# A change to a kernel

A Trainium2 kernel in Tile for eight cores. Each change is traced through the code before it is run; then its result is given, and at the end why.

## The inputs

From the reference program:

~~~python
D_MODEL = 1024
BATCH = 1
SEQ = 512
DEPTH = 2
GRID_W = 64
CTX_LEN = 256
N_MIXERS = 2
N_HEADS = 8
KV_HEADS = 2
GROUP = N_HEADS // KV_HEADS
HEAD_DIM = D_MODEL // N_HEADS
Q_DIM = N_HEADS * HEAD_DIM
KV_DIM = KV_HEADS * HEAD_DIM
AXIS_DIM = HEAD_DIM // 2
AXIS_PAIRS = AXIS_DIM // 2
ROPE_THETA = 10000.0
Q_BLOCK = 128
ATTN_SCALE = 1.0 / math.sqrt(HEAD_DIM)
POOL_WINDOWS = (2, 4, 8, 16)
POOL_GROUPS = len(POOL_WINDOWS)
POOL_CH = D_MODEL // POOL_GROUPS
D_FF = 2816
CONV_W = 3
N_MOD = 6
EPS = 1e-6
kernel_name = "hybrid_attn_pool_convffn_diffusion_trunk"
_drawn_inputs = setup_float32
def setup_float32(seed: int = 0) -> dict:
    key = jax.random.key(0)
    ks = jax.random.split(key, 32)
    f32 = jnp.float32
    n_attn = (DEPTH + N_MIXERS - 1) // N_MIXERS
    n_pool = DEPTH // N_MIXERS
    nrm = lambda k, shape, s: jax.random.normal(k, shape, f32) * s
    gain = lambda k, shape: 1.0 + 0.05 * jax.random.normal(k, shape, f32)
    return {
        "x": nrm(ks[0], (BATCH, SEQ, D_MODEL), 1.0),
        "c": nrm(ks[1], (BATCH, D_MODEL), 1.0),
        "ctx": nrm(ks[2], (BATCH, CTX_LEN, D_MODEL), 1.0),
        "c_ctx": nrm(ks[3], (D_MODEL,), 1.0),
        "w_mod": nrm(ks[4], (DEPTH, D_MODEL, N_MOD * D_MODEL), 0.5 * D_MODEL ** -0.5),
        "b_mod": nrm(ks[5], (DEPTH, N_MOD * D_MODEL), 0.02),
        "g_pre_mix": gain(ks[6], (DEPTH, D_MODEL)),
        "g_post_mix": gain(ks[7], (DEPTH, D_MODEL)),
        "g_pre_ffn": gain(ks[8], (DEPTH, D_MODEL)),
        "g_post_ffn": gain(ks[9], (DEPTH, D_MODEL)),
        "w_qkv": nrm(ks[10], (n_attn, D_MODEL, Q_DIM + 2 * KV_DIM), D_MODEL ** -0.5),
        "g_q": gain(ks[11], (n_attn, HEAD_DIM)),
        "g_k": gain(ks[12], (n_attn, HEAD_DIM)),
        "w_o": nrm(ks[13], (n_attn, Q_DIM, D_MODEL), Q_DIM ** -0.5),
        "w_pool": nrm(ks[14], (n_pool, POOL_GROUPS, POOL_CH, POOL_CH), POOL_CH ** -0.5),
        "b_pool": nrm(ks[15], (n_pool, POOL_GROUPS, POOL_CH), 0.02),
        "pool_scale": gain(ks[16], (n_pool, D_MODEL)),
        "w_up": nrm(ks[17], (DEPTH, D_MODEL, 2 * D_FF), D_MODEL ** -0.5),
        "conv_w": nrm(ks[18], (DEPTH, CONV_W, D_FF), CONV_W ** -0.5),
        "conv_b": nrm(ks[19], (DEPTH, D_FF), 0.02),
        "w_down": nrm(ks[20], (DEPTH, D_FF, D_MODEL), D_FF ** -0.5),
    }
def setup_float32(seed=0):
    import zlib
    import numpy as np
    out = dict(_drawn_inputs(seed))
    spreads = {}
    factors = {'g_pre_mix': 3.556,
     'g_post_mix': 2.795,
     'g_post_ffn': 2.804,
     'g_q': 8.0,
     'g_k': 8.0,
     'b_pool': 8.0,
     'pool_scale': 4.211,
     'conv_b': 8.0}
    for name, (base, spread) in spreads.items():
        noise = np.random.default_rng([zlib.crc32(name.encode()), seed]).standard_normal(out[name].shape)
        drawn = base * np.exp(spread * noise) if base else spread * noise
        out[name] = __import__('jax').numpy.asarray(drawn.astype(out[name].dtype))
    for name, factor in factors.items():
        out[name] = (out[name] * factor).astype(out[name].dtype)
    return out
def setup_inputs():
    return {k: jnp.asarray(v).astype(jnp.bfloat16) for k, v in setup_float32(0).items()}
~~~

## The kernel

This version passes the check below.

~~~python
import math
import ml_dtypes
import numpy as np
import concourse.bass as bass
from concourse import mybir
from concourse.libnrt import get_dma_mask_from_physical, logical_to_physical_core_id
A = mybir.ActivationFunctionType
O = mybir.AluOpType
X = mybir.AxisListType
BF = mybir.dt.bfloat16
F16 = mybir.dt.float16
F32 = mybir.dt.float32
ALL = ("core_a", "core_b", "hbm")
RG = [list(range(8))]
EPS = 1e-6
SCALE = 1.0 / math.sqrt(128.0)
INFLIGHT = 4
WARM_A, WARM_B, WARM_C = 6, 5, 3
FFM = [(0, 128), (128, 128), (256, 96)]
def input_shard_spec():
    return {
        "x": (None, ALL, None),
        "ctx": (None, ALL, None),
        "c": (None, ALL),
        "c_ctx": (ALL,),
        "w_mod": (None, ALL, None),
        "conv_w": (None, None, ALL),
        "conv_b": (None, ALL),
    }
def _tables():
    inv = 10000.0 ** (-np.arange(32, dtype=np.float64) / 32)
    t = np.arange(512)
    ang = np.stack([(t // 64)[:, None] * inv, (t % 64)[:, None] * inv], axis=1)
    cos, sin = np.cos(ang), np.sin(ang)
    C = np.stack([cos, cos], axis=2).reshape(512, 128)
    S = np.stack([-sin, sin], axis=2).reshape(512, 128)
    rope = np.zeros((8, 128, 2, 96), np.float32)
    rope[:, :, 0, 64:] = 1.0
    for r in range(8):
        rope[r, :, 0, :64] = C[r * 64:(r + 1) * 64].T
        rope[r, :, 1, :64] = S[r * 64:(r + 1) * 64].T
    own = np.zeros((8, 128, 2, 4, 64), np.float32)
    halo = np.zeros((8, 128, 4, 64), np.float32)
    for r in range(8):
        for g, w in enumerate((2, 4, 8, 16)):
            for u in range(64):
                tt = r * 64 + u
                lo, hi = max(0, tt - w // 2), min(512, tt + w - w // 2)
                for s in range(lo, hi):
                    v = 1.0 / (hi - lo) - (1.0 if s == tt else 0.0)
                    rs, us = s // 64, s % 64
                    if rs == r:
                        own[r, us, 0, g, u] = v
                        own[r, 64 + us, 1, g, u] = v
                    elif us < 8:
                        halo[r, rs * 8 + us, g, u] = v
                    else:
                        halo[r, 64 + rs * 8 + us - 56, g, u] = v
    band = np.concatenate([own.reshape(8, 128, 512), halo.reshape(8, 128, 256)], axis=2)
    return rope, band.astype(np.float16)
def _consts16():
    ident = np.eye(128)
    perm = np.zeros((128, 128))
    for d in range(128):
        perm[d ^ 32, d] = 1.0
    p = np.arange(128)
    comb = (p[:, None] % 64 == p[None, :] % 64) / 1024.0
    combc = (p[:, None] % 32 == p[None, :] % 32) / 1024.0
    return np.concatenate([ident, perm, comb, combc], axis=1).astype(np.float16)
def kernel(tc, ins, outs):
    nc = tc.nc
    out = outs[0]
    V, S, G, T, SP = nc.vector, nc.scalar, nc.gpsimd, nc.tensor, nc.sync
    rope_np, band_np = _tables()
    rope_d = nc.inline_tensor(rope_np, name="rope_tab")
    band_d = nc.inline_tensor(band_np, name="band_tab")
    c16_d = nc.inline_tensor(_consts16(), name="c16_tab")
    pid = SP.partition_id()
    SYNC = mybir.DependencyInfo(mybir.DependencyClass.Sync, mybir.DependencyReason.DATA)
    with (
        tc.sbuf_pool(name="sb", bufs=1) as sb,
        tc.sbuf_pool(name="wk", bufs=1) as wk,
        tc.psum_pool(name="pp", bufs=1) as pp,
        tc.manual_schedule(),
    ):
        def bank(name):
            return pp.tile([128, 512], F32, name=name, tag="b", bufs=8)
        recent = []
        gates = []
        def gate(i):
            gates.append(i)
        def wload(dst, src):
            i = SP.dma_start(out=dst, in_=src)
            if len(recent) >= INFLIGHT:
                tc.add_manual_dep(i.ins, recent[-INFLIGHT].ins.name, SYNC, reason="bounded prefetch")
            while gates:
                tc.add_manual_dep(i.ins, gates.pop().ins.name, SYNC, reason="after the exchange")
            recent.append(i)
        cc = sb.tile([128, 2], BF, name="cc")
        S.dma_start(out=cc[:, 0:1], in_=ins["c"].rearrange("o p -> p o"))
        S.preload_act_table_set("natural_log_exp_and_others")
        eps = sb.tile([128, 1], F32, name="eps")
        V.memset(eps[:], EPS)
        zero = sb.tile([128, 1], F32, name="zero")
        V.memset(zero[:], 0.0)
        onesb = sb.tile([128, 128], BF, name="onesb")
        V.memset(onesb[:], 1.0)
        mean = sb.tile([128, 128], BF, name="mean")
        V.memset(mean[:], 1.0 / 128)
        warm = sb.tile([128, 512], BF, name="warm")
        V.memset(warm[:], 0.0)
        def warmup(n, b=None):
            b = bank("pw") if b is None else b
            for _ in range(n):
                T.matmul(b[:], warm[:, 0:128], warm[:], start=True, stop=True)
        xf = sb.tile([128, 512], BF, name="xf")
        cf = sb.tile([64, 512], BF, name="cf")
        wm0 = sb.tile([128, 6144], BF, name="wm0", tag="wm")
        c16 = sb.tile([128, 4, 128], F16, name="c16")
        SP.dma_start(out=cc[:, 1:2], in_=ins["c_ctx"][:].unsqueeze(1))
        wload(wm0[:, 0:1024], ins["w_mod"][0, :, 0:1024])
        wload(wm0[:, 1024:2048], ins["w_mod"][0, :, 1024:2048])
        S.dma_start(out=xf[0:64, :], in_=ins["x"][0, :, 0:512])
        SP.dma_start(out=xf[64:128, :], in_=ins["x"][0, :, 512:1024])
        S.dma_start(out=c16[:], in_=c16_d[:, :].rearrange("p (k f) -> p k f", k=4))
        SP.dma_start(out=cf[0:32, :], in_=ins["ctx"][0, :, 0:512])
        S.dma_start(out=cf[32:64, :], in_=ins["ctx"][0, :, 512:1024])
        pa = sb.tile([114, 128], BF, name="pa")
        pb = sb.tile([56, 128], BF, name="pb")
        cv = sb.tile([8, 352], BF, name="cv")
        brow = sb.tile([1, 1024], BF, name="brow")
        G.dma_start(out=pa[0:96, :], in_=ins["b_mod"].rearrange("l (k p) -> (l k) p", p=128))
        G.dma_start(out=pa[96:112, :], in_=ins["g_pre_mix"].rearrange("l (k p) -> (l k) p", p=128))
        G.dma_start(out=pa[112:113, :], in_=ins["g_q"][:, :])
        G.dma_start(out=pa[113:114, :], in_=ins["g_k"][:, :])
        wkv = sb.tile([128, 8, 512], BF, name="wkv", tag="wkv")
        wq = [sb.tile([128, 8, 512], BF, name=f"wq{hq}", tag=f"wdn10{hq}") for hq in range(2)]
        wq_r = ins["w_qkv"][0].rearrange("(j p) n -> p j n", p=128)
        def load_qkv():
            for q in range(1, 4):
                wload(wkv[:, 2 * q:2 * q + 2, :], wq_r[:, 2 * q:2 * q + 2, 1024:1536])
            SP.dma_start(out=rope[:], in_=rope_d[bass.ds(pid, 1)].rearrange("o p c t -> (o p) c t"))
            load_q(0, range(4))
            load_q(1, range(3))
        def load_q(hq, qs):
            for q in qs:
                wload(wq[hq][:, 2 * q:2 * q + 2, :], wq_r[:, 2 * q:2 * q + 2, hq * 512:(hq + 1) * 512])
        def load_q1():
            load_q(1, range(3, 4))
        def load_mod0():
            for q in range(4):
                wload(wm0[:, 2048 + q * 1024:3072 + q * 1024], ins["w_mod"][0, :, 2048 + q * 1024:3072 + q * 1024])
        wload(wkv[:, 0:2, :], wq_r[:, 0:2, 1024:1536])
        rope = sb.tile([128, 2, 96], F32, name="rope")
        band = sb.tile([128, 768], F16, name="band")
        wo = sb.tile([128, 8, 1024], BF, name="wo", tag="bigB")
        wup = [None] * 2
        wdn = [[None] * 3 for l in range(2)]
        wm1 = sb.tile([128, 6144], BF, name="wm1", tag="wm")
        wpl = sb.tile([128, 4, 2, 256], BF, name="wpl")
        def load_wo():
            wo_r = ins["w_o"][0].rearrange("(j p) n -> p j n", p=128)
            for q in range(8):
                wload(wo[:, q, :], wo_r[:, q, :])
        def load_pool():
            for g in range(0, 4, 2):
                wload(wpl[:, g:g + 2], ins["w_pool"][0, g:g + 2].rearrange("g (k p) e -> p g k e", p=128))
            SP.dma_start(out=band[:], in_=band_d[bass.ds(pid, 1)].rearrange("o p f -> (o p) f"))
        def load_mod1(qs):
            for q in qs:
                wload(wm1[:, q * 1024:(q + 1) * 1024], ins["w_mod"][1, :, q * 1024:(q + 1) * 1024])
        def load_up(l, parts=range(4)):
            wup[l] = wup[l] or sb.tile([128, 8, 2, 352], BF, name=f"wup{l}", tag="wup")
            r = ins["w_up"][l].rearrange("(j p) n -> p j n", p=128)
            for part in parts:
                q, hv = part // 2, part % 2
                wload(wup[l][:, 4 * q:4 * q + 4, hv, :], r[:, 4 * q:4 * q + 4, bass.ds(pid * 352 + hv * 2816, 352)])
        def load_dn(l, m, qs=range(8)):
            r = ins["w_down"][l].rearrange("(r k) n -> k r n", k=352)
            o, n = FFM[m]
            tag = f"wdn{l}{m}" if l == 0 else ("bigA", "bigB", "wdn00")[m]
            if wdn[l][m]:
                t = None
            elif tag == "bigA":
                t = [sb.tile([128, 4, 1024], BF, name=f"wdn{l}{m}{i}", tag=f"wdn10{i}") for i in range(2)]
            else:
                w = sb.tile([128, 8, 1024], BF, name=f"wdn{l}{m}", tag=tag)
                t = [w[:, 0:4, :], w[:, 4:8, :]]
            wdn[l][m] = wdn[l][m] or t
            t = wdn[l][m]
            for q in qs:
                wload(t[q // 4][0:n, q % 4, :], r[o:o + n, q, :])
        ident, perm = c16[:, 0, :], c16[:, 1, :]
        cmb = sb.tile([128, 2, 128], F32, name="cmb")
        comb, combc = cmb[:, 0, :], cmb[:, 1, :]
        def rstd(dst, ms, bias=eps):
            n = dst.shape[0]
            S.activation(dst, ms, A.Ln, bias=bias[0:n, :])
            S.activation(dst, dst, A.Exp, scale=-0.5, bias=zero[0:n, :])
        def rstd_sqrt(dst, ms, bias=eps):
            S.activation(dst, ms, A.Sqrt, bias=bias[0:dst.shape[0], :])
            V.reciprocal(dst, dst)
        nothing = lambda *a: None
        def gather(dst, src, pattern):
            with tc.collective(replica_groups=RG, shared_outs=[dst], sems=1) as col:
                (recv,) = col.sems
                inc = col.remote_dma_broadcast_einops(dst, src, remote_sem=recv, repeat=pattern)
                col.wait_inc(recv, inc, acquire=[dst])
        pw = bank("pw")
        warmup(8, pw)
        sc = sb.tile([128, 2], F16, name="sc")
        e1 = sb.tile([128, 2], F32, name="e1")
        S.activation(e1[:], cc[:], A.Exp, scale=-1.0)
        V.tensor_scalar(e1[:], e1[:], 1.0, None, O.add)
        V.reciprocal(e1[:], e1[:])
        V.tensor_tensor(sc[:], e1[:], cc[:], O.mult)
        pm = bank("pm")
        for kj in range(16):
            T.matmul(pm[:, kj * 2:kj * 2 + 2], wm0[:, kj * 128:(kj + 1) * 128], sc[:], start=True, stop=True)
        mp = sb.tile([128, 32], F32, name="mp")
        gate(V.tensor_copy(mp[:], pm[:, 0:32]))
        load_qkv()
        ma = sb.tile([128, 8, 32], F32, name="ma")
        gather(ma[:], mp[:], "R p f -> S p R f")
        for i, n in enumerate(("g_post_mix", "g_pre_ffn", "g_post_ffn")):
            G.dma_start(out=pb[i * 16:(i + 1) * 16, :], in_=ins[n].rearrange("l (k p) -> (l k) p", p=128))
        G.dma_start(out=pb[48:56, :], in_=ins["pool_scale"].rearrange("l (k p) -> (l k) p", p=128))
        G.dma_start(out=cv[0:6, :], in_=ins["conv_w"].rearrange("l j f -> (l j) f"))
        G.dma_start(out=cv[6:8, :], in_=ins["conv_b"][:, :])
        G.dma_start(out=brow[:], in_=ins["b_pool"].rearrange("l g e -> l (g e)"))
        junkA = wk.tile([128, 512], BF, name="junkA")
        junkV = wk.tile([128, 512], BF, name="junkV")
        V.tensor_copy(cmb[:], c16[:, 2:4, :])
        r0 = sb.tile([128, 1], F32, name="r0")
        rc = sb.tile([64, 1], F32, name="rc")
        s2 = sb.tile([128, 1], F32, name="s2")
        sy = sb.tile([128, 1], F32, name="sy")
        ssc = sb.tile([64, 1], F32, name="ssc")
        ptp = bank("ptp")
        T.matmul(ptp[:, 0:114], pa[:], ident[0:114, 0:114], start=True, stop=True)
        S.activation(junkA[:], xf[:], A.Square, accum_out=sy[:])
        S.activation(junkA[0:64, :], cf[:], A.Square, accum_out=ssc[:])
        pst, pstc = bank("pst"), bank("pstc")
        T.matmul(pst[:, 0:1], comb, sy[:], start=True, stop=True)
        T.matmul(pstc[0:64, 0:1], combc[0:64, 0:64], ssc[:], start=True, stop=True)
        pcol = sb.tile([128, 114], F32, name="pcol")
        V.tensor_copy(pcol[:], ptp[:, 0:114])
        rstd(r0[:], pst[:, 0:1])
        bmod = pcol[:, 0:96].rearrange("p (l k j) -> p l k j", l=2, k=6)
        gpre = pcol[:, 96:112].rearrange("p (l j) -> p l j", l=2)
        m1 = sb.tile([128, 2, 8, 2], F32, name="m1")
        V.tensor_reduce(m1[:].rearrange("p k j v -> p (k j v)"), ma[:].rearrange("p r f -> p f r"), X.X, O.add)
        V.tensor_tensor(m1[:], m1[:], bmod[:, 0, 0:2, :].unsqueeze(3).to_broadcast([128, 2, 8, 2]), O.add)
        Gm = sb.tile([128, 2, 8], F32, name="Gm")
        V.scalar_tensor_tensor(Gm[:].rearrange("p v j -> p j v"), m1[:, 1, :, :], 1.0,
                               gpre[:, 0, :].unsqueeze(2).to_broadcast([128, 8, 2]), O.add, O.mult)
        def diag_of(r, n, name):
            d = wk.tile([128, 128], F16, name=name, tag=name)
            V.tensor_scalar(d[0:n, 0:n], ident[0:n, 0:n], r, None, O.mult)
            return d
        def transposed(b, src, n, d):
            for i in range(4):
                T.matmul(b[:, i * n:(i + 1) * n], src[0:n, i * 128:(i + 1) * 128], d[0:n, 0:n], start=True, stop=True)
        dx = diag_of(r0[:], 128, "dx")
        rstd(rc[:], pstc[0:64, 0:1])
        dc = diag_of(rc[:], 64, "dc")
        bx, bc = bank("bx"), bank("bc")
        transposed(bx, xf, 128, dx)
        transposed(bc, cf, 64, dc)
        warmup(WARM_A, pw)
        hT = sb.tile([128, 8, 96], F16, name="hT")
        t1 = wk.tile([128, 512], F32, name="t1", tag="t1")
        t2 = wk.tile([128, 512], F32, name="t2", tag="t2")
        for v, b, nt, o, t in ((0, bx, 64, 0, t1), (1, bc, 32, 64, t2)):
            n = 4 * nt * 2
            tv = t[:, 0:n].rearrange("p (h i t) -> p h i t", h=2, i=4)
            gb = Gm[:, v, :].rearrange("p (h i) -> p h i", h=2).unsqueeze(3).to_broadcast([128, 2, 4, nt])
            V.tensor_tensor(tv, b[:, 0:n].rearrange("p (i h t) -> p h i t", i=4, h=2), gb, O.mult)
            V.tensor_tensor(hT[:, :, o:o + nt], t[:, 0:n].rearrange("p (j t) -> p j t", j=8),
                            m1[:, 0, :, v].unsqueeze(2).to_broadcast([128, 8, nt]), O.add)
        nsx0 = sb.tile([128, 1], F32, name="nsx0")
        V.tensor_scalar(nsx0[:], pst[:, 0:1], -1.0, None, O.mult)
        bex0 = sb.tile([128, 1], F32, name="bex0")
        V.tensor_scalar(bex0[:], pst[:, 0:1], EPS, None, O.add)
        gq, gk = pcol[:, 112:113], pcol[:, 113:114]
        kown = sb.tile([128, 2, 96], F16, name="kown")
        vown = sb.tile([96, 256], BF, name="vown")
        kall = sb.tile([128, 8, 2, 96], F16, name="kall")
        vall = sb.tile([96, 8, 256], BF, name="vall")
        pk, pv_ = bank("pk"), bank("pv")
        for g in range(2):
            for j in range(8):
                T.matmul(pk[:, g * 96:(g + 1) * 96], wkv[:, j, g * 128:(g + 1) * 128], hT[:, j, :],
                         start=(j == 0), stop=(j == 7))
        sqk = wk.tile([128, 192], BF, name="sqk")
        S.activation(sqk[:], pk[:, 0:192], A.Square)
        rawk = wk.tile([128, 192], F16, name="rawk")
        V.tensor_scalar(rawk[:], pk[:, 0:192], gk, None, O.mult)
        psq = [bank("psq0"), bank("psq1")]
        def q_mm(heads):
            for h in heads:
                for j in range(8):
                    T.matmul(psq[h // 4][:, h % 4 * 64:h % 4 * 64 + 64], wq[h // 4][:, j, h % 4 * 128:h % 4 * 128 + 128],
                             hT[:, j, 0:64], start=(j == 0), stop=(j == 7))
        pkp, pko = bank("pkp"), bank("pko")
        def v_mm(js):
            for j in js:
                T.matmul(pv_[0:96, 0:256], hT[:, j, :], wkv[:, j, 256:512], start=(j == 0), stop=(j == 7))
        v_mm(range(4))
        T.matmul(pko[:, 0:192], mean[:], sqk[:], start=True, stop=True)
        v_mm(range(4, 6))
        T.matmul(pkp[:, 0:192], perm, rawk[:], start=True, stop=True)
        v_mm(range(6, 8))
        q_mm(range(4))
        rsk = wk.tile([128, 192], F32, name="rsk")
        rstd(rsk[:], pko[:, 0:192])
        def rope_mul(t, src, which, nh, tt):
            V.tensor_tensor(t[:, 0:nh * tt].rearrange("p (h t) -> p h t", h=nh), src.rearrange("p (h t) -> p h t", h=nh),
                            rope[:, which, 0:tt].unsqueeze(1).to_broadcast([128, nh, tt]), O.mult)
        rope_mul(t1, rawk[:], 0, 2, 96)
        rope_mul(t2, pkp[:, 0:192], 1, 2, 96)
        V.tensor_tensor(t1[:, 0:192], t1[:, 0:192], t2[:, 0:192], O.add)
        gqs = sb.tile([128, 1], F32, name="gqs")
        gate(V.tensor_tensor(kown[:].rearrange("p g t -> p (g t)"), t1[:, 0:192], rsk[:], O.mult))
        gather(kall[:], kown[:], "R p g t -> S p R g t")
        load_q1()
        load_mod0()
        load_wo()
        load_up(0)
        load_dn(0, 0, range(6))
        V.tensor_scalar(gqs[:], gq, SCALE, None, O.mult)
        q16 = [sb.tile([128, 4, 64], F16, name=f"q16{i}") for i in range(2)]
        rq = [sb.tile([128, 2], F32, name=f"rq{i}") for i in range(2)]
        nrq = [sb.tile([128, 2], F32, name=f"nrq{i}") for i in range(2)]
        raws, pqps, sqqs = {}, {}, {}
        def q_perm(i):
            rawq = raws[i] = wk.tile([128, 256], F16, name="rawq", tag="rawq", bufs=2)
            V.tensor_scalar(rawq[:], psq[i][:, 0:256], gqs[:], None, O.mult)
            pqps[i] = bank("pqp")
            T.matmul(pqps[i][:, 0:256], perm, rawq[:], start=True, stop=True)
        def q_sq(i):
            sqq = sqqs[i] = wk.tile([128, 256], BF, name="sqq", tag="sqq", bufs=2)
            S.activation(sqq[:], psq[i][:, 0:256], A.Square)
        def q_rms(i):
            pqs = bank("pqs")
            for qt in range(2):
                T.matmul(pqs[:, qt:qt + 1], sqqs[i][:, qt * 128:(qt + 1) * 128], mean[:, 0:1], start=True, stop=True)
            rstd(rq[i][:], pqs[:, 0:2])
        def q_rope(i):
            rope_mul(t1, raws[i][:], 0, 4, 64)
            rope_mul(t2, pqps[i][:, 0:256], 1, 4, 64)
            V.tensor_tensor(q16[i][:].rearrange("p h t -> p (h t)"), t1[:, 0:256], t2[:, 0:256], O.add)
        def q_neg(i):
            V.tensor_scalar(nrq[i][:], rq[i][:], -1.0, None, O.mult)
        q_perm(0)
        q_sq(0)
        q_rms(0)
        S.copy(vown[:], pv_[0:96, 0:256])
        gather(vall[:], vown[:], "R p f -> S p R f")
        q_rope(0)
        q_neg(0)
        pt2 = bank("pt2")
        T.matmul(pt2[:, 0:56], pb[:], ident[0:56, 0:56], start=True, stop=True)
        for m, (o, n) in enumerate(FFM):
            T.matmul(pt2[0:n, 64 + m * 8:72 + m * 8], cv[:, o:o + n], ident[0:8, 0:8], start=True, stop=True)
        pco2 = sb.tile([128, 56], F32, name="pco2")
        S.copy(pco2[:], pt2[:, 0:56])
        cvc = sb.tile([128, 3, 8], F32, name="cvc")
        S.copy(cvc[:, 0:2, :], pt2[:, 64:80].rearrange("p (m k) -> p m k", m=2))
        S.copy(cvc[0:96, 2, :], pt2[0:96, 80:88])
        gvec = pco2[:, 0:48].rearrange("p (n l j) -> p n l j", n=3, l=2)
        pscol = pco2[:, 48:56]
        ma2 = sb.tile([128, 8, 32], F32, name="ma2")
        pm2 = []
        def mod0_mm():
            pm2.append(bank("pm2"))
            for kj in range(32):
                T.matmul(pm2[0][:, kj:kj + 1], wm0[:, 2048 + kj * 128:2048 + (kj + 1) * 128], sc[:, 0:1], start=True, stop=True)
        def mod0_exchange():
            mp2 = sb.tile([128, 32], F32, name="mp2")
            S.copy(mp2[:], pm2[0][:, 0:32])
            gather(ma2[:], mp2[:], "R p f -> S p R f")
        def diag8(eng, col_ap, name):
            dd = wk.tile([128, 8, 128], F16, name="dd" + name, tag="ddp" if eng is G else "dd")
            eng.tensor_tensor(dd[:], ident.unsqueeze(1).to_broadcast([128, 8, 128]),
                              col_ap.unsqueeze(2).to_broadcast([128, 8, 128]), O.mult)
            return dd
        ddps = diag8(G, pscol, "ps")
        nbs, sms, Ps, sbk, dps, pTs, oTs = {}, {}, {}, {}, {}, {}, {}
        def scores(qt):
            sbk[qt] = (bank("sa"), bank("sb"))
            for hh in range(2):
                T.matmul(sbk[qt][hh][:, 0:384], q16[qt // 2][:, qt % 2 * 2:qt % 2 * 2 + 2, :], kall[:, 4 * hh:4 * hh + 4, qt // 2, :],
                         start=True, stop=True)
        def rowmax(qt, other=None, before_nb=None):
            steps = inv_sum(other) if other is not None else iter(())
            m = wk.tile([128, 2], F32, name="mx", tag="mx", bufs=4)
            for hh in range(2):
                V.tensor_reduce(m[:, hh:hh + 1], sbk[qt][hh][:, 0:384], X.X, O.max)
                next(steps, None)
            if before_nb:
                before_nb()
            n = wk.tile([128, 1], F32, name="nb", tag="nb", bufs=4)
            V.scalar_tensor_tensor(n[:], m[:, 0:1], m[:, 1:2], nrq[qt // 2][:, qt % 2:qt % 2 + 1], O.max, O.mult)
            nbs[qt] = n
            next(steps, None)
        def expo(qt, between=None):
            s = wk.tile([128, 2], F32, name="sm", tag="sm", bufs=4)
            p = wk.tile([128, 768], F16, name="P", tag="P", bufs=3)
            for hh in range(2):
                S.activation(p[:, hh * 384:(hh + 1) * 384], sbk[qt][hh][:, 0:384], A.Exp, scale=rq[qt // 2][:, qt % 2:qt % 2 + 1],
                             bias=nbs[qt][:], accum_out=s[:, hh:hh + 1])
                if between and hh == 0:
                    between()
            Ps[qt], sms[qt] = p, s
        def inv_sum(qt):
            s = sms[qt]
            ss = wk.tile([128, 1], F32, name="ss", tag="ss", bufs=2)
            V.tensor_tensor(ss[:], s[:, 0:1], s[:, 1:2], O.add)
            yield
            V.reciprocal(ss[:], ss[:])
            yield
            dps[qt] = wk.tile([128, 128], F16, name="dp", tag="dp", bufs=3)
            V.tensor_scalar(dps[qt][:], ident, ss[:], None, O.mult)
            yield
        pTb, pos = {}, {}
        def transp_mm(qt, nwarm=0):
            pTb[qt] = (bank("pt0"), bank("pt1"))
            if nwarm:
                warmup(nwarm, pTb[qt][0])
            for r in range(8):
                T.matmul(pTb[qt][r // 4][0:96, r % 4 * 128:(r % 4 + 1) * 128], Ps[qt][:, r * 96:(r + 1) * 96], dps[qt][:],
                         start=True, stop=True)
            pTs[qt] = [wk.tile([96, 4, 128], F16, name="pT", tag=f"pT{hh}", bufs=2) for hh in range(2)]
        def transp_ev(qt, hh):
            src = pTb[qt][hh][0:96, :].rearrange("p (r t) -> p r t", r=4)
            S.copy(pTs[qt][hh][:], src) if hh == 0 else V.tensor_copy(pTs[qt][hh][:], src)
        def pv_mm(qt):
            g = qt // 2
            po = bank("po")
            for r in range(8):
                T.matmul(po[:, 0:128], vall[:, r, g * 128:(g + 1) * 128], pTs[qt][r // 4][:, r % 4, :],
                         start=(r == 0), stop=(r == 7))
            pos[qt] = po
        def oT_of(qt):
            oTs[qt] = wk.tile([128, 2, 64], F16, name="oT", tag="oT", bufs=3)
            return oTs[qt][:].rearrange("p h t -> p (h t)")
        def o_ev(qt):
            S.copy(oT_of(qt), pos[qt][:, 0:128])
        def wo_part(qt):
            for cb in range(2):
                for hh in range(2):
                    for hf in range(2):
                        c0 = hf * 512 + cb * 256
                        T.matmul(psy[cb][hf * 64:(hf + 1) * 64, 0:256], oTs[qt][:, hh, :], wo[:, 2 * qt + hh, c0:c0 + 256],
                                 start=(qt == 0 and hh == 0), stop=(qt == 3 and hh == 1), tile_position=(0, 64 * hf))
        scores(0)
        scores(1)
        warmup(1)
        q_mm(range(4, 8))
        rowmax(0)
        expo(0)
        rowmax(1)
        warmup(3)
        q_perm(1)
        expo(1, lambda: q_sq(1))
        warmup(3)
        q_rope(1)
        q_rms(1)
        scores(2)
        scores(3)
        mod0_mm()
        rowmax(2, 0, lambda: q_neg(1))
        transp_mm(0, 3)
        expo(2)
        mod0_exchange()
        rowmax(3, 1)
        transp_ev(0, 0)
        transp_ev(0, 1)
        transp_mm(1, 2)
        expo(3)
        pv_mm(0)
        transp_ev(1, 0)
        for _ in inv_sum(2):
            pass
        transp_ev(1, 1)
        transp_mm(2, 1)
        o_ev(0)
        for _ in inv_sum(3):
            pass
        transp_ev(2, 0)
        transp_ev(2, 1)
        transp_mm(3)
        pv_mm(1)
        psy = [bank("psyA"), bank("psyB")]
        transp_ev(3, 0)
        transp_ev(3, 1)
        m2 = sb.tile([128, 4, 8], F32, name="m2")
        V.tensor_reduce(m2[:].rearrange("p k j -> p (k j)"), ma2[:].rearrange("p r f -> p f r"), X.X, O.add)
        V.tensor_tensor(m2[:], m2[:], bmod[:, 0, 2:6, :], O.add)
        gg = sb.tile([128, 4, 8], F32, name="gg")
        V.tensor_tensor(gg[:, 0, :], m2[:, 0, :], gvec[:, 0, 0, :], O.mult)
        ddm0 = diag8(V, gg[:, 0, :], "m0")
        o_ev(1)
        pv_mm(2)
        wo_part(0)
        wo_part(1)
        o_ev(2)
        pv_mm(3)
        o_ev(3)
        wo_part(2)
        def row_mm(dd, name):
            b = bank("row" + name)
            for h in range(2):
                T.matmul(b[h * 64:(h + 1) * 64, :], onesb[:, 0:64], dd[:, 4 * h:4 * h + 4, :], start=True, stop=True,
                         tile_position=(0, 64 * h))
            return b
        def row_of(dd, name, eng=None):
            b = row_mm(dd, name)
            r = sb.tile([128, 512], F32, name="row" + name, tag="row" + name[0], bufs=1)
            V.tensor_copy(r[:], b[:]) if eng is V else S.copy(r[:], b[:])
            return r
        rowm0 = row_of(ddm0, "m0", V)
        wo_part(3)
        V.tensor_tensor(gg[:, 1, :], m2[:, 3, :], gvec[:, 2, 0, :], O.mult)
        Gf0 = sb.tile([128, 8], F32, name="Gf0")
        V.scalar_tensor_tensor(Gf0[:], m2[:, 2, :], 1.0, gvec[:, 1, 0, :], O.add, O.mult)
        COLS = (slice(0, 256), slice(256, 512))
        def post(ps, ggrow, x, nsx, bex, apart, fill, mid=None, lnexp=False):
            t = wk.tile([128, 512], BF, name="tp", tag="t2")
            syy, sxt, stt = (wk.tile([128, 2], F32, name=n, tag=n, bufs=2) for n in ("syy", "sxt", "stt"))
            ry, v, u, rn = (wk.tile([128, 1], F32, name=n, tag=n, bufs=2) for n in ("ry", "v", "u", "rn"))
            n = 2 if apart else 1
            def square(cb):
                c = COLS[cb]
                S.activation(junkA[:, c], ps[cb][:, 0:256], A.Square, accum_out=syy[:, cb:cb + 1])
                V.tensor_tensor(t[:, c], ps[cb][:, 0:256], ggrow[:, c], O.mult)
            def dots(c, k):
                V.scalar_tensor_tensor(junkV[:, c], t[:, c], 2.0, x[:, c], O.mult, O.mult, accum_out=sxt[:, k:k + 1])
                S.activation(junkA[:, c], t[:, c], A.Square, accum_out=stt[:, k:k + 1])
            square(0)
            if apart:
                dots(COLS[0], 0)
            square(1)
            fill[2](None)
            st, st2 = bank("st"), bank("st2")
            for k in range(2):
                T.matmul(st[:, 0:1], comb, syy[:, k:k + 1], start=(k == 0), stop=(k == 1))
            if lnexp:
                rstd(ry[:], st[:, 0:1])
            else:
                S.activation(ry[:], st[:, 0:1], A.Sqrt, bias=eps[:])
            dots(COLS[1] if apart else slice(0, 512), n - 1)
            if not lnexp:
                V.reciprocal(ry[:], ry[:])
            fill[0](ps[0])
            w = wk.tile([128, 2], F32, name="w", tag="w", bufs=2)
            V.scalar_tensor_tensor(w[:, 0:n], stt[:, 0:n], ry[:], sxt[:, 0:n], O.mult, O.add, accum_out=v[:] if apart else None)
            T.matmul(st2[:, 0:1], comb, v[:] if apart else w[:, 0:1], start=True, stop=True)
            fill[1](ps[0])
            V.scalar_tensor_tensor(u[:], st2[:, 0:1], ry[:], nsx[:], O.mult, O.max)
            if lnexp:
                rstd(rn[:], u[:], bex)
            else:
                S.activation(rn[:], u[:], A.Sqrt, bias=bex[:])
                if mid:
                    mid(t, ry)
                V.reciprocal(rn[:], rn[:])
            def advance():
                n = sb.tile([128, 1], F32, name="nsx", tag="nsx", bufs=2)
                V.tensor_tensor(n[:], nsx[:], u[:], O.subtract)
                b = sb.tile([128, 1], F32, name="bex", tag="bex", bufs=2)
                V.tensor_tensor(b[:], bex[:], u[:], O.add)
                return n, b
            return t, ry, rn, advance
        def resid(t, ry, xres, name):
            xn = sb.tile([128, 512], F32, name="xr" + name, tag="xr", bufs=2)
            V.scalar_tensor_tensor(xn[:], t[:], ry[:], xres[:], O.mult, O.add)
            return xn
        psrow = sb.tile([128, 1024], F16, name="psrow")
        psr = []
        def fill_psr(b):
            for h in range(2):
                psr.append(bank("psr"))
                T.matmul(psr[h][:], onesb[:], ddps[:, 4 * h:4 * h + 4, :], start=True, stop=True)
        def dummy(n):
            return lambda b: warmup(n, b)
        ta = post(psy, rowm0, xf, nsx0, bex0, False, (fill_psr, dummy(4), nothing), lnexp=True)
        def ffn(l, tup, xres, xbf, gcol, shcol, after_h, fill, after_a):
            t, ryp, rn, advance = tup
            d = wk.tile([128, 128], F16, name="dx", tag="dx")
            S.activation(d[:], ident, A.Copy, scale=rn[:])
            d2 = wk.tile([128, 128], F16, name="d2", tag="dc")
            V.tensor_scalar(d2[:], ident, rn[:], ryp[:], O.mult, O.mult)
            bt = [bank("bf0"), bank("bf1"), bank("bf2")]
            js = [[0], [4], [1, 5], [2, 3, 6, 7]]
            def tr(i, second):
                k = min(i, 2)
                o = (i - k) * 128
                T.matmul(bt[k][:, o:o + 128], (t if second else xbf)[:, i * 128:(i + 1) * 128], (d2 if second else d)[:],
                         start=second, stop=not second)
            for i in range(4):
                tr(i, True)
                tr(i, False)
            hp = [sb.tile([128, len(j), 64], BF, name=f"h{l}{k}", tag=f"h{k}") for k, j in enumerate(js)]
            hall = [sb.tile([128, 8, len(j), 64], BF, name=f"hall{l}{k}", tag=f"hall{k}") for k, j in enumerate(js)]
            with tc.collective(replica_groups=RG, shared_outs=[x[:] for x in hall], sems=4) as col:
                for k, jj in enumerate(js):
                    for n, j in enumerate(jj):
                        hf, i = j // 4, j % 4
                        o = max(i - 2, 0) * 128 + hf * 64
                        src = bt[min(i, 2)][:, o:o + 64]
                        if k < 3:
                            V.tensor_scalar(hp[k][:, n, :], src, gcol[:, j:j + 1], shcol[:, j:j + 1], O.mult, O.add)
                        else:
                            last = S.activation(hp[k][:, n, :], src, A.Identity, scale=gcol[:, j:j + 1], bias=shcol[:, j:j + 1])
                for k in range(4):
                    inc = col.remote_dma_broadcast_einops(hall[k][:], hp[k][:], remote_sem=col.sems[k],
                                                          repeat="R p a t -> S p R a t")
                    col.wait_inc(col.sems[k], inc, acquire=[hall[k][:]])
            gate(last)
            after_h()
            xin = resid(t, ryp, xres, f"f{l}")
            sums = advance()
            pg = [None] * 3
            pv = [None] * 3
            def up(ps, m, gv, k):
                o, n = FFM[m]
                for n_, j in enumerate(js[k]):
                    T.matmul(ps[0:n, :], wup[l][:, j, gv, o:o + n], hall[k][:, :, n_, :],
                             start=(k == 0), stop=(k == 3 and n_ == 3))
            warmup(WARM_B)
            for m in range(3):
                pg[m] = bank(f"pg{m}")
            for k in range(3):
                for m in range(3):
                    up(pg[m], m, 0, k)
            fill[0]()
            gs = []
            for m, (o, n) in enumerate(FFM):
                w = lambda k: cvc[0:n, m, l * 3 + k:l * 3 + k + 1]
                up(pg[m], m, 0, 3)
                g = wk.tile([128, 512], F32, name="gs", tag="gs", bufs=3)
                S.activation(g[0:n, :], pg[m][0:n, :], A.Identity, scale=w(1), bias=cvc[0:n, m, 6 + l:7 + l])
                V.scalar_tensor_tensor(g[0:n, 1:512], pg[m][0:n, 0:511], w(0), g[0:n, 1:512], O.mult, O.add)
                V.scalar_tensor_tensor(g[0:n, 0:511], pg[m][0:n, 1:512], w(2), g[0:n, 0:511], O.mult, O.add)
                gs.append(g)
            for m, (o, n) in enumerate(FFM):
                S.activation(gs[m][0:n, :], gs[m][0:n, :], A.Silu)
            S.preload_act_table_set("sqrt_and_others")
            fill[2]()
            aall = [sb.tile([128, 8, 64], BF, name=f"aall{l}{m}", tag=f"aall{m}") for m in range(3)]
            with tc.collective(replica_groups=RG, shared_outs=[x[:] for x in aall], sems=3) as col:
                for m, (o, n) in enumerate(FFM):
                    pv[m] = bank(f"pv{m}")
                    for k in range(4):
                        up(pv[m], m, 1, k)
                    a = sb.tile([128, 8, 64], BF, name=f"a{l}{m}", tag=f"a{m}")
                    last = V.tensor_tensor(a[0:n].rearrange("p s t -> p (s t)"), gs[m][0:n, :], pv[m][0:n, :], O.mult)
                    inc = col.remote_dma_broadcast_einops(aall[m][0:n], a[0:n], remote_sem=col.sems[m],
                                                          rearrange="R p S t -> S p R t")
                    col.wait_inc(col.sems[m], inc, acquire=[aall[m][0:n]])
            gate(last)
            after_a()
            fill[3]()
            py = [bank("pyA"), bank("pyB")]
            for m, (o, n) in enumerate(FFM):
                if m == 2:
                    fill[4](xin)
                order = [(r, cb) for r in range(8) for cb in range(2)] if m < 2 else [(r, cb) for cb in range(2) for r in range(8)]
                for r, cb in order:
                    for hf in range(2):
                        c0 = hf * 512 + cb * 256
                        T.matmul(py[cb][hf * 64:(hf + 1) * 64, 0:256], aall[m][0:n, r, :],
                                 wdn[l][m][r // 4][0:n, r % 4, c0:c0 + 256],
                                 start=(m == 0 and r == 0), stop=(m == 2 and r == 7), tile_position=(0, 64 * hf))
            return py, xin, sums
        m3 = sb.tile([128, 6, 8], F32, name="m3")
        Gm1 = sb.tile([128, 8], F32, name="Gm1")
        Gf1 = sb.tile([128, 8], F32, name="Gf1")
        ma3 = sb.tile([128, 8, 16], F32, name="ma3")
        ma4 = sb.tile([128, 8, 24], F32, name="ma4")
        wps = sb.tile([128, 4, 2, 256], F16, name="wps", tag="wkv")
        brp = sb.tile([1, 1024], F16, name="brp")
        rows, dds = {}, {}
        def after_h0():
            load_dn(0, 0, range(6, 8))
            load_dn(0, 1)
            load_dn(0, 2)
            load_mod1((1, 2))
            load_pool()
            load_mod1((3, 4, 5))
            dds["f0"] = diag8(V, gg[:, 1, :], "f0")
            S.preload_act_table_set("silu_and_others")
            for h in range(2):
                S.copy(psrow[:, h * 512:(h + 1) * 512], psr[h][:])
        def fill00():
            rows["f0"] = row_of(dds["f0"], "f0")
            V.tensor_tensor(brp[:], brow[:], psrow[0:1, :], O.mult)
        mp3 = [sb.tile([128, 8 * n], F32, name=f"mp3{n}") for n in (2, 3)]
        def mod1(k0, n):
            b = bank("pm3")
            for kj in range(8 * n):
                c0 = (k0 * 8 + kj) * 128
                T.matmul(b[:, kj:kj + 1], wm1[:, c0:c0 + 128], sc[:, 0:1], start=True, stop=True)
            return S.copy(mp3[n - 2][:], b[:, 0:8 * n])
        def after_a0():
            pass
        x1b = wk.tile([128, 512], BF, name="x1b", tag="xb", bufs=2)
        def keep_x1(xin):
            S.copy(x1b[:], xin[:])
        py0, x1, sums0 = ffn(0, ta, xf, xf, Gf0[:], m2[:, 1, :], after_h0, (fill00, nothing, nothing, nothing, keep_x1), after_a0)
        xw = wk.tile([128, 512], BF, name="xw", tag="xb", bufs=2)
        def mid0(t, ry):
            V.scalar_tensor_tensor(xw[:], t[:], ry[:], x1b[:], O.mult, O.add)
        tb = post(py0, rows["f0"], x1b, *sums0, True, (lambda b: mod1(1, 2), dummy(5), dummy(2)), mid0)
        xn = sb.tile([128, 512], BF, name="xn")
        load_up(1, (0,))
        gate(V.tensor_scalar(xn[:], xw[:], tb[2][:], None, O.mult))
        load_up(1, (1,))
        halo = sb.tile([128, 2, 512], BF, name="halo")
        with tc.collective(replica_groups=RG, shared_outs=[ma3[:], halo[:]], sems=2) as col:
            mrecv, recv = col.sems
            inc3 = col.remote_dma_broadcast_einops(ma3[:], mp3[0][:], remote_sem=mrecv, repeat="R p f -> S p R f")
            inc = 0
            for e in range(2):
                for h in range(2):
                    p0 = h * 64 + e * 56
                    inc += col.remote_dma_broadcast_einops(halo[e * 64:(e + 1) * 64, h, :], xn[p0:p0 + 8, :],
                                                           remote_sem=recv, repeat="R p f -> S (R p) f")
            col.wait_inc(mrecv, inc3, acquire=[ma3[:]])
            col.wait_inc(recv, inc, acquire=[halo[:]])
        bown = band[:, 0:512].rearrange("p (h g t) -> p h g t", h=2, g=4)
        bhal = band[:, 512:768].rearrange("p (g t) -> p g t", g=4)
        pt = bank("pt")
        def pool_mm(own):
            for j in range(8):
                h, i, g = j // 4, j % 4, j // 2
                T.matmul(pt[:, j * 64:(j + 1) * 64], xn[:, i * 128:(i + 1) * 128] if own else halo[:, h, i * 128:(i + 1) * 128],
                         bown[:, h, g, :] if own else bhal[:, g, :], start=own and j == 0, stop=not own and j == 7)
        pool_mm(True)
        gate(mod1(3, 3))
        gather(ma4[:], mp3[1][:], "R p f -> S p R f")
        load_up(1, (2, 3))
        load_dn(1, 0, range(5))
        warmup(2)
        pv = psrow[:].rearrange("p (g e) -> p g e", g=4)
        def scale_pool(g):
            V.tensor_tensor(wps[:, g], wpl[:, g], pv[:, g].unsqueeze(1).to_broadcast([128, 2, 256]), O.mult)
        scale_pool(0)
        scale_pool(2)
        def mods(k0, n, ma):
            V.tensor_reduce(m3[:, k0:k0 + n, :].rearrange("p k j -> p (k j)"), ma[:].rearrange("p r f -> p f r"), X.X, O.add)
            V.tensor_tensor(m3[:, k0:k0 + n, :], m3[:, k0:k0 + n, :], bmod[:, 1, k0:k0 + n, :], O.add)
        mods(1, 2, ma3)
        V.tensor_tensor(gg[:, 2, :], m3[:, 2, :], gvec[:, 0, 1, :], O.mult)
        V.scalar_tensor_tensor(Gm1[:], m3[:, 1, :], 1.0, gpre[:, 1, :], O.add, O.mult)
        dds["m1"] = dd = wk.tile([128, 8, 128], F16, name="ddm1", tag="dd")
        for j in range(8):
            S.activation(dd[:, j, :], ident, A.Copy, scale=gg[:, 2, j:j + 1])
        scale_pool(1)
        scale_pool(3)
        pool_mm(False)
        warmup(3)
        pld = [sb.tile([128, 2, 2, 64], BF, name=f"pld{g2}") for g2 in range(2)]
        for g2 in range(2):
            V.tensor_tensor(pld[g2][:], pt[:].rearrange("p (h g k t) -> p g h k t", h=2, g=2, k=2)[:, g2],
                            Gm1[:].rearrange("p (h g k) -> p g h k", h=2, g=2)[:, g2].unsqueeze(3).to_broadcast([128, 2, 2, 64]), O.mult)
        x2 = resid(tb[0], tb[1], x1, "b")
        sums1 = tb[3]()
        pyp = [bank("pypA"), bank("pypB")]
        for g2 in range(2):
            for k in range(3):
                for h in range(2):
                    g = 2 * h + g2
                    o = pyp[g2][h * 64:(h + 1) * 64, 0:256]
                    if k == 0:
                        T.matmul(o, onesb[0:1, 0:64], brp[:, g * 256:(g + 1) * 256], start=True, stop=False,
                                 tile_position=(0, 64 * h))
                    else:
                        T.matmul(o, pld[g2][:, h, k - 1, :], wps[:, g, k - 1, :], start=False, stop=(k == 2),
                                 tile_position=(0, 64 * h))
            if g2 == 0:
                rows["m1"] = row_of(dds["m1"], "m1")
        mods(3, 3, ma4)
        V.tensor_tensor(gg[:, 3, :], m3[:, 5, :], gvec[:, 2, 1, :], O.mult)
        V.scalar_tensor_tensor(Gf1[:], m3[:, 4, :], 1.0, gvec[:, 1, 1, :], O.add, O.mult)
        tcx = post(pyp, rows["m1"], xw, *sums1, False, (dummy(2), dummy(4), dummy(2)))
        def fill11():
            rows["f1"] = row_of(dds["f1"], "f1")
        def after_h1():
            load_dn(1, 0, range(5, 8))
            load_dn(1, 1)
            load_dn(1, 2)
            S.preload_act_table_set("silu_and_others")
            dds["f1"] = diag8(V, gg[:, 3, :], "f1")
        py1, x3, _ = ffn(1, tcx, x2, xw, Gf1[:], m3[:, 3, :], after_h1, (fill11, nothing, nothing, nothing, nothing), nothing)
        t = wk.tile([128, 512], F32, name="tl", tag="t2")
        syl = wk.tile([128, 2], F32, name="syl", tag="syy", bufs=2)
        for cb, c in enumerate(COLS):
            S.activation(junkA[:, c], py1[cb][:, 0:256], A.Square, accum_out=syl[:, cb:cb + 1])
            V.tensor_tensor(t[:, c], py1[cb][:, 0:256], rows["f1"][:, c], O.mult)
        ps = bank("st")
        for k in range(2):
            T.matmul(ps[:, 0:1], comb, syl[:, k:k + 1], start=(k == 0), stop=(k == 1))
        ry = wk.tile([128, 1], F32, name="ryl", tag="ry", bufs=2)
        rstd_sqrt(ry[:], ps[:, 0:1])
        xo = [sb.tile([128, 256], BF, name=f"xo{pc}") for pc in range(2)]
        xall = [sb.tile([128, 8, 256], BF, name=f"xall{pc}", tag=("hall3", "wkv")[pc]) for pc in range(2)]
        for pc in range(2):
            c = slice(pc * 256, (pc + 1) * 256)
            V.scalar_tensor_tensor(xo[pc][:], t[:, c], ry[:], x3[:, c], O.mult, O.add)
        with tc.collective(replica_groups=RG, shared_outs=[x[:] for x in xall], sems=2) as col:
            for arm in tc.SwitchCoreId([mybir.EngineType.Pool], n=128):
                rank = arm.logical % 8
                base = arm.logical - rank
                node = arm.pa.phys - logical_to_physical_core_id(arm.logical, 0)
                root = logical_to_physical_core_id(base, 0) + node
                for pc in range(2):
                    col.remote_dma(xall[pc][:, rank, :], xo[pc][:], remote_sem=col.sems[pc], pid=root % 8,
                                   routing_id=arm.pa.rid, dma_engine_mask=get_dma_mask_from_physical(arm.pa.phys, root))
                if rank == 0:
                    peers = [logical_to_physical_core_id(base + r, 0) + node for r in range(8)]
                    inc = sum(get_dma_mask_from_physical(p, root).bit_count() for p in peers)
                    for pc in range(2):
                        col.wait_inc(col.sems[pc], inc, acquire=[xall[pc][:]])
        with tc.If(pid == 0):
            for pc in range(2):
                for h in range(2):
                    SP.dma_start(
                        out=out[0, :, h * 512 + pc * 256:h * 512 + pc * 256 + 256].rearrange("(r t) f -> t r f", r=8),
                        in_=xall[pc][h * 64:(h + 1) * 64, :, :])
~~~

## The check

Each version is built for the chip and then run in the instruction-level simulator with its race detector on. The run must end, and the outputs must be finite and agree with the reference within bounds. A version can fail by a data race, a semaphore race, a deadlock, NaN or inf, wrong values, a read of memory that it has not written, or a refusal by the build. The simulator fills memory that was never written with NaN and refuses most reads of bytes that still belong to an earlier tile. Tile gives a tile its slot at its first write; tiles of one tag take their slots in the order in which the code first writes them, while other ready work may be reordered; a deadlock over slots is found when the kernel is built. The race detector takes semaphore waits and drains, with what follows from them, as order. Queue order serves between TensorE's matmuls and transposes, except in the row-tile case below; on another engine it does not order a compute instruction's write after an earlier compute instruction's read, whatever the distance. It also counts as data races, when nothing orders them, two engines on one PSUM bank and 32-partition quadrant, reads included; two matmuls from different row tiles of one tiling mode into one bank and quadrant; and two Pool instructions in which different Q7 cores both read or both write the same 16 partitions, the cores being counted from each operand's start partition. A wait on an engine's compute instruction covers its earlier compute instructions. Most reads of SBUF or PSUM bytes last written under another tensor's name are refused, padding included.

## Change 1, to the kernel above

~~~diff
--- before.py
+++ after.py
@@ -620,7 +620,7 @@
                     col.wait_inc(col.sems[k], inc, acquire=[hall[k][:]])
             gate(last)
             after_h()
-            xin = resid(t, ryp, xres, f"f{l}")
+            xin = resid(t, ryp, xres(), f"f{l}")
             sums = advance()
             pg = [None] * 3
             pv = [None] * 3
@@ -709,11 +709,14 @@
         x1b = wk.tile([128, 512], BF, name="x1b", tag="xb", bufs=2)
         def keep_x1(xin):
             S.copy(x1b[:], xin[:])
-        py0, x1, sums0 = ffn(0, ta, xf, xf, Gf0[:], m2[:, 1, :], after_h0, (fill00, nothing, nothing, nothing, keep_x1), after_a0)
+        py0, x1, sums0 = ffn(0, ta, lambda: xf, xf, Gf0[:], m2[:, 1, :], after_h0, (fill00, nothing, nothing, nothing, keep_x1), after_a0)
         xw = wk.tile([128, 512], BF, name="xw", tag="xb", bufs=2)
         def mid0(t, ry):
             V.scalar_tensor_tensor(xw[:], t[:], ry[:], x1b[:], O.mult, O.add)
-        tb = post(py0, rows["f0"], x1b, *sums0, True, (lambda b: mod1(1, 2), dummy(5), dummy(2)), mid0)
+        def fill_mod1(b):
+            mod1(1, 2)
+            warmup(2, b)
+        tb = post(py0, rows["f0"], x1b, *sums0, True, (fill_mod1, dummy(5), dummy(2)), mid0)
         xn = sb.tile([128, 512], BF, name="xn")
         load_up(1, (0,))
         gate(V.tensor_scalar(xn[:], xw[:], tb[2][:], None, O.mult))
@@ -756,18 +759,19 @@
         V.tensor_tensor(gg[:, 2, :], m3[:, 2, :], gvec[:, 0, 1, :], O.mult)
         V.scalar_tensor_tensor(Gm1[:], m3[:, 1, :], 1.0, gpre[:, 1, :], O.add, O.mult)
         dds["m1"] = dd = wk.tile([128, 8, 128], F16, name="ddm1", tag="dd")
-        for j in range(8):
+        for j in range(4):
             S.activation(dd[:, j, :], ident, A.Copy, scale=gg[:, 2, j:j + 1])
         scale_pool(1)
         scale_pool(3)
+        for j in range(4, 8):
+            V.tensor_scalar(dd[:, j, :], ident, gg[:, 2, j:j + 1], None, O.mult)
+        sums1 = tb[3]()
         pool_mm(False)
         warmup(3)
         pld = [sb.tile([128, 2, 2, 64], BF, name=f"pld{g2}") for g2 in range(2)]
         for g2 in range(2):
             V.tensor_tensor(pld[g2][:], pt[:].rearrange("p (h g k t) -> p g h k t", h=2, g=2, k=2)[:, g2],
                             Gm1[:].rearrange("p (h g k) -> p g h k", h=2, g=2)[:, g2].unsqueeze(3).to_broadcast([128, 2, 2, 64]), O.mult)
-        x2 = resid(tb[0], tb[1], x1, "b")
-        sums1 = tb[3]()
         pyp = [bank("pypA"), bank("pypB")]
         for g2 in range(2):
             for k in range(3):
@@ -782,10 +786,12 @@
                                  tile_position=(0, 64 * h))
             if g2 == 0:
                 rows["m1"] = row_of(dds["m1"], "m1")
-        mods(3, 3, ma4)
-        V.tensor_tensor(gg[:, 3, :], m3[:, 5, :], gvec[:, 2, 1, :], O.mult)
-        V.scalar_tensor_tensor(Gf1[:], m3[:, 4, :], 1.0, gvec[:, 1, 1, :], O.add, O.mult)
-        tcx = post(pyp, rows["m1"], xw, *sums1, False, (dummy(2), dummy(4), dummy(2)))
+        def fill_mods(b):
+            warmup(4, b)
+            mods(3, 3, ma4)
+            V.tensor_tensor(gg[:, 3, :], m3[:, 5, :], gvec[:, 2, 1, :], O.mult)
+            V.scalar_tensor_tensor(Gf1[:], m3[:, 4, :], 1.0, gvec[:, 1, 1, :], O.add, O.mult)
+        tcx = post(pyp, rows["m1"], xw, *sums1, False, (dummy(2), fill_mods, dummy(2)))
         def fill11():
             rows["f1"] = row_of(dds["f1"], "f1")
         def after_h1():
@@ -794,7 +800,7 @@
             load_dn(1, 2)
             S.preload_act_table_set("silu_and_others")
             dds["f1"] = diag8(V, gg[:, 3, :], "f1")
-        py1, x3, _ = ffn(1, tcx, x2, xw, Gf1[:], m3[:, 3, :], after_h1, (fill11, nothing, nothing, nothing, nothing), nothing)
+        py1, x3, _ = ffn(1, tcx, lambda: resid(tb[0], tb[1], x1, "b"), xw, Gf1[:], m3[:, 3, :], after_h1, (fill11, nothing, nothing, nothing, nothing), nothing)
         t = wk.tile([128, 512], F32, name="tl", tag="t2")
         syl = wk.tile([128, 2], F32, name="syl", tag="syy", bufs=2)
         for cb, c in enumerate(COLS):
~~~

### Trace

**Step 1. The hunks in order.**
- `ffn`: `xres` becomes a callable, and `resid(t, ryp, xres(), f"f{l}")` calls it after `after_h()`.
- The `ffn(0, ...)` call passes `lambda: xf`. `fill_mod1` adds two warm-up matmuls into `ps[0]` after `mod1(1, 2)`.
- `ddm1` (tag "dd"): slices 0 to 3 stay on ScalarE, slices 4 to 7 move to VectorE after `scale_pool(3)`. `sums1 = tb[3]()` moves before `pool_mm(False)`. `x2 = resid(...)` is removed there.
- `mods(3, 3, ma4)`, `gg[:, 3, :]` and `Gf1` move into `fill_mods`, which runs as `fill[1]` of the third `post`, after four warm-ups into `ps[0]`.
- The `ffn(1, ...)` call passes `lambda: resid(tb[0], tb[1], x1, "b")`, so the second residual is now issued inside the second `ffn`. Tags touched: "xr" (two slots), "ry", "t2".

**Step 2. The `lambda: xf` call.** In `ffn(0)`, `xres()` returns `xf`, the tile passed before. `resid` then reads `xres[:]` as before. Nothing in the data changes.

**Step 3. `fill_mod1`.** `mod1` takes a bank "pm3", runs 16 matmuls and copies columns 0 to 15 to `mp3[0]`. The warm-ups then write all of `py0[0]`, 128 partitions by 512 columns, with `start=True, stop=True`. Could they destroy data still needed? The readers of `py0[0]` are the Square and the multiply in `square(0)`, both issued before `fill[0](ps[0])`. Tile records those reads as a write-after-read dependency and makes the matmuls wait. After that, `post` works from `t`. `warm` is 128 by 512 and was set by memset. This closes on `fill[0](ps[0])` standing after `square(1)`.

**Step 4. `ddm1` split over two engines.** `dd[:, j, :]` for j = 4 to 7 is `V.tensor_scalar(dd[:, j, :], ident, gg[:, 2, j:j + 1], None, O.mult)`. The input is fp16 in SBUF, the scalar is a [128, 1] fp32 pointer, and the output is fp16 in SBUF, all starting at partition 0. The same form appears in `diag_of`. The slices are disjoint, 256 bytes per partition each, and eight are written in total. `row_mm` reads `dd[:, 0:4, :]` and `dd[:, 4:8, :]` later, so every byte is written under `ddm1` first. `gg[:, 2, :]` is written just above. No fault follows.

**Step 5. `sums1` earlier.** `advance` reads `nsx`, `bex` and `u` of the second `post`, all complete by data dependency. Its results are the second allocations of tags "nsx" and "bex", two slots each. The third allocation, in `ffn(1)`, reuses the slot of `sums0`, whose last reader is `tb[3]()`, now even earlier. The old order had no need of `x2` here.

**Step 6. `fill_mods`.** The third `post` issues `square`, the dots, `fill[0]`, `w`, the `st2` matmul, then `fill_mods(ps[0])`. Do consumers come later? `Gf1[:]` and `m3[:, 3, :]` are read in `ffn(1)` at the `hp` evacuations; `gg[:, 3, :]` is read in `after_h1`. All follow `post`. `ma4` is acquired by its gather, issued much earlier. The warm-ups write `pyp[0]` after both `square(0)` reads, as in step 3. Each write precedes its read.

**Step 7. Tag "ry", read later through `tb[1]`.** Three `post` calls allocate `ry` with two slots: first slot 0, second slot 1, third slot 0 again. `tb[1]` is slot 1 and survives the third `post`. `ryl` is the next to take slot 1, after `ffn(1)`, when the residual has read it. This one holds.

**Step 8. Tag "xr".** `x1` is allocation 1 and `x2` allocation 2. `x3` is allocation 3 and needs the slot of `x1`. The argument `xres()` is evaluated before `resid` creates `x3`, so the reader of `x1` is issued first. That order is sound.

**Step 9. Tag "t2", read later through `tb[0]`.** `post` creates `t = wk.tile([128, 512], BF, name="tp", tag="t2")` with no `bufs`, and `wk` is `tc.sbuf_pool(name="wk", bufs=1)`. There is one slot.
- First `post`: `ta[0]` takes it from the rope tile; it is last read by the residual in `ffn(0)`.
- Second `post`: `tb[0]` takes it. Readers are the dots, `mid0`, and now the deferred `resid(tb[0], tb[1], x1, "b")`.
- Third `post`: the first write of `tcx[0]` is `V.tensor_tensor(t[:, c], ps[cb][:, 0:256], ggrow[:, c], O.mult)` in `square(0)`. It needs the slot, hence the release of `tb[0]`, which depends on every accessor, the deferred residual included.

In the old code `x2 = resid(...)` stood before the third `post`, so the release came first. Now it stands in `ffn(1)`, after `d2`, the `tr` transposes and the first exchange, and all of these read the new `t`.

**Step 10. Could the residual be brought forward?** Its operands are `tb[0]`, `tb[1]`, `x1` and a free "xr" slot; none depends on the third `post`, so the data alone forms no cycle. The kernel, however, runs under `tc.manual_schedule()`. If the code order is kept on VectorE, the write in `square(0)` stands in front of `V.scalar_tensor_tensor(xn[:], t[:], ry[:], xres[:], O.mult, O.add)` and waits for it. VectorE is a strict FIFO, as the Trainium skill's TensorE page states, so the later read can never start. The slot cycle is then write of `tcx[0]`, release of `tb[0]`, residual b, and back through the queue. Only a scheduler that hoists the ready residual past the blocked multiply escapes. The body of `manual_schedule` is not printed, so this remains the one uncertainty.

**Step 11. Could it be stale data instead?** Tile withholds a slot until its release, so the new tile cannot overwrite `tb[0]` early. A wrong value or a stale read would need that bookkeeping to be bypassed, and no printed line does so.

**Step 12. Forecast.** The moves into `fill_mod1`, `fill_mods` and the split `ddm1` hold, as do tags "ry", "xr", "nsx" and "bex". The fault lies with tag "t2": one slot, and the last reader of the old tile is issued behind the first write of the new. The build is expected to report a deadlock over slots, unless the residual is reordered ahead of the third `post`, in which case nothing else found here would fail.

Verdict before the run: it deadlocks (chance of passing: 27 in 100).

### Result

The version deadlocked.

~~~text
concourse.bass_interp.DeadlockException: Deadlock detected!
Tile tp_1241 (needed by I-1250, InstTensorTensor from kernel.py::537) is waiting for a slot of tag 't2' of pool 'wk' (bufs=1); all of that tag's slots are held by tp_1062.
If the tiles on a line above must be live at the same time, raise bufs= for their tag or give some of them another tag.
Core 0, ins I-1252, InstTensorTensor from kernel.py::537 deadlocked waiting for instruction I-1250, InstTensorTensor from kernel.py::537 to start in instruction I-1252
Core 0, ins I-1261, InstTensorScalarPtr from kernel.py::539 deadlocked waiting for instruction I-1250, InstTensorTensor from kernel.py::537 to complete in instruction I-1261
Core 0, ins I-1261, InstTensorScalarPtr from kernel.py::539 deadlocked waiting for instruction I-1252, InstTensorTensor from kernel.py::537 to complete in instruction I-1261
Core 0, ins I-1262, InstActivation from kernel.py::540 deadlocked waiting for instruction I-1250, InstTensorTensor from kernel.py::537 to complete in instruction I-1262
Core 0, ins I-1262, InstActivation from kernel.py::540 deadlocked waiting for instruction I-1252, InstTensorTensor from kernel.py::537 to complete in instruction I-1262
Core 0, ins I-1263, InstReciprocal from kernel.py::555 deadlocked waiting for instruction I-1261, InstTensorScalarPtr from kernel.py::539 to start in instruction I-1263
Core 0, ins I-1264, InstMatmult from kernel.py::115 deadlocked waiting for instruction I-1250, InstTensorTensor from kernel.py::537 to complete in instruction I-1264
Core 0, ins I-1265, InstMatmult from kernel.py::115 deadlocked waiting for instruction I-1250, InstTensorTensor from kernel.py::537 to complete in instruction I-1265
Core 0, ins I-1265, InstMatmult from kernel.py::115 deadlocked waiting for instruction I-1264, InstMatmult from kernel.py::115 to start in instruction I-1265
Core 0, ins I-1267, InstTensorScalarPtr from kernels/tile_ow
~~~

## Trying a fix

Step 9 found it: tp_1241 is `tcx[0]`, whose line-537 write I-1250 wants the one "t2" slot, and tp_1062 is `tb[0]`, kept for the deferred residual. Both must live together; the third `post` can take tag "t1", idle since `q_rope(1)`. The message is cut after I-1267.

~~~diff
--- before.py
+++ after.py
@@ -527,6 +527,6 @@
         V.scalar_tensor_tensor(Gf0[:], m2[:, 2, :], 1.0, gvec[:, 1, 0, :], O.add, O.mult)
         COLS = (slice(0, 256), slice(256, 512))
-        def post(ps, ggrow, x, nsx, bex, apart, fill, mid=None, lnexp=False):
-            t = wk.tile([128, 512], BF, name="tp", tag="t2")
+        def post(ps, ggrow, x, nsx, bex, apart, fill, mid=None, lnexp=False, ttag="t2"):
+            t = wk.tile([128, 512], BF, name="tp", tag=ttag)
             syy, sxt, stt = (wk.tile([128, 2], F32, name=n, tag=n, bufs=2) for n in ("syy", "sxt", "stt"))
             ry, v, u, rn = (wk.tile([128, 1], F32, name=n, tag=n, bufs=2) for n in ("ry", "v", "u", "rn"))
@@ -792,5 +792,5 @@
             V.tensor_tensor(gg[:, 3, :], m3[:, 5, :], gvec[:, 2, 1, :], O.mult)
             V.scalar_tensor_tensor(Gf1[:], m3[:, 4, :], 1.0, gvec[:, 1, 1, :], O.add, O.mult)
-        tcx = post(pyp, rows["m1"], xw, *sums1, False, (dummy(2), fill_mods, dummy(2)))
+        tcx = post(pyp, rows["m1"], xw, *sums1, False, (dummy(2), fill_mods, dummy(2)), ttag="t1")
         def fill11():
             rows["f1"] = row_of(dds["f1"], "f1")
~~~

`tcx[0]` takes the slot of the rope tile `t1`, read for the last time in `q_rope(1)`, so `square(0)` need not wait for `tb[0]`. No space is added: "t1" already holds 512 fp32 columns. `tl` takes "t2" only after the residual inside `ffn(1)`. Tags "ry", "xr" and "nsx" still release in code order. What remains is a second fault that the build's deadlock hid, in `fill_mods` or the split `ddm1`; none was found. Chance of passing: 90 in 100.

The patched version passed the check.

The pass confirms that `tcx[0]` and `tb[0]` need separate slots, and that no second fault stood behind the deadlock; the patched version was not run on a chip. The patch cures the fault and keeps every move of the change. It gives up no overlap that the code shows, since the rope products in "t1" are long consumed. `tl` still takes "t2", after the deferred residual, and needs no mending. No run tested `fill_mod1`, `fill_mods` or the split `ddm1` alone.

## Why change 1 failed

A tag with one slot carries one live tile: the next tile's first write waits for every access to the tile before it. Where a reader of the old tile runs on the same engine as that write and the engine keeps code order, the reader has to stand ahead of the write; on any engine, it must not depend on something that waits for the write. The rule comes from slots being given at the first write and from `tc.manual_schedule()` keeping the code order on VectorE. Before the change, `x2 = resid(tb[0], tb[1], x1, "b")` stood before the third `post`, which therefore found the slot releasable.

On a chip. The build stops while the instructions are being ordered, so no program exists and nothing reaches a chip.

The trace in hindsight. The forecast was right. Steps 9 and 10 decided it. Step 10 left one guess, whether `manual_schedule`, whose body is not printed, would hoist the ready residual; the result settles that it was not hoisted past the blocked write. One sentence of step 9 is false: of `d2`, the `tr` transposes and the first exchange, only the `tr` matmuls with `second` True read the new `t`; `d2` reads `ident`, `rn` and `ryp`, and the exchange sends `hp`. The forecast does not rest on it, because the write in `square(0)` alone stands in front of the residual. The deadlock message shows nothing about the moves into `fill_mod1`, `fill_mods` or the split `ddm1`; the patched version keeps them all and passes.

To carry over. When a change defers a read of a tile under `manual_schedule`, list every later first write under the same tag up to the read's new place, and count the tag's slots against the tiles then live.
